# A change to a kernel

A Trainium2 kernel in raw Bass. Each change is traced through the code before it is run; then its result is given, and at the end why.

## The inputs

From the reference program:

~~~python
D_MODEL = 2048
BATCH = 1
SEQ = 256
DEPTH = 1
HEAD_DIM = 128
GRID_W = 64
Q_BLOCK = 128
A_Q_HEADS = 8
A_KV_HEADS = 2
A_GROUP = A_Q_HEADS // A_KV_HEADS
B_HEADS = 8
WIN_ROWS_MAX = 8
WIN_COLS = 16
A_WIDTH = A_Q_HEADS * HEAD_DIM
B_WIDTH = B_HEADS * HEAD_DIM
MIX_WIDTH = A_WIDTH + B_WIDTH
A_KV_WIDTH = A_KV_HEADS * HEAD_DIM
IN_WIDTH = A_WIDTH + 2 * A_KV_WIDTH + 3 * B_WIDTH
D_FF = 4 * D_MODEL
PLE_DIM = 256
ROPE_THETA = 10000.0
ROPE_AXIS_DIM = HEAD_DIM // 2
NORM_EPS = 1e-6
CTX_LEN = 256
D_CONV = D_MODEL // 2
CONV_WIDTH = 31
CONV_PAD = (CONV_WIDTH - 1) // 2
D_HGRN = D_MODEL // 2
HGRN_HEAD_DIM = 128
HGRN_HEADS = D_HGRN // HGRN_HEAD_DIM
HGRN_CHUNK = 64
D_FF_2 = 4 * D_MODEL
N_MOD = 6
EPS = 1e-6
D_IN = 5 * D_HGRN + 2 * D_CONV + 2 * D_MODEL
_drawn_inputs = setup_inputs
def setup_inputs(seed=0):
    out = dict(first_inputs(seed))
    for name, value in second_inputs(seed + 1).items():
        if name != "x":
            out[name + "_2"] = value
    return out
def setup_inputs(seed=0):
    import zlib
    import numpy as np
    out = dict(_drawn_inputs(seed))
    spreads = {}
    factors = {'q_norm': 3.73,
     'k_norm': 3.203,
     'pre_ple_norm': 5.635,
     'ctx_2': 8.0,
     'c_ctx_2': 8.0,
     'b_mod_2': 3.637,
     'norm_pre_mix_2': 5.952,
     'norm_post_mix_2': 7.9,
     'norm_pre_mlp_2': 6.643,
     'norm_post_mlp_2': 7.849,
     'conv_dw_b_2': 64.0,
     'conv_ln_g_2': 64.0,
     'conv_ln_b_2': 200.0,
     'hgrn_lb_logits_2': 8.0,
     'hgrn_norm_g_2': 8.0}
    for name, (base, spread) in spreads.items():
        noise = np.random.default_rng([zlib.crc32(name.encode()), seed]).standard_normal(out[name].shape)
        drawn = base * np.exp(spread * noise) if base else spread * noise
        out[name] = __import__('jax').numpy.asarray(drawn.astype(out[name].dtype))
    for name, factor in factors.items():
        out[name] = (out[name] * factor).astype(out[name].dtype)
    return out
~~~

## The kernel

This version passes the check below. Parts that the changes do not touch are left out, as marked.

~~~python
from contextlib import ExitStack
import numpy as np
import concourse.bass as bass
from concourse import mybir
ALU = mybir.AluOpType
ACT = mybir.ActivationFunctionType
F32 = mybir.dt.float32
F32R = mybir.dt.float32r
I8 = mybir.dt.int8
AX_X = mybir.AxisListType.X
P = 128
T = 256
TH = T // P
D = 2048
KT = D // P
NCH = 512
HD = 128
GRID = 64
ROWS = T // GRID
# ... lines 20 to 27 left out
DH = 1024
# ... lines 29 to 32 left out
NMOD = 6
# ... lines 34 to 49 left out
        _n += _rows
NCOL = _n
NCOL_MB = NCOL - 128
LB0 = COL["hgrn_lb_logits_2"]
# ... lines 54 to 60 stand in the diff
NORMS = ["norm0", "norm1", "norm2"] + MODS
POSTS = ["post0", "post1", "post2", "post3", "post4"]
ROOTS = ["norm0", "post0", "norm1", "normc", "post1", "norm2", "post2", "norm3", "post3", "norm4", "post4"]
RMS = {k: n for n, k in enumerate(ROOTS)}
WHOLE = {k: n for n, k in enumerate(("norm0", "norm1", "normc", "post1", "norm2"))}
def shape_constants():
# ... lines 67 to 84 left out
    split = []
    for m in LEVELS:
        first = np.array([b + i for b in range(0, P, 2 * m) for i in range(m)])
        mid = q // (2 * m) * (2 * m) + m
        second = q >= mid
        fwd = np.where(second, (j >= mid) & (j <= q), (j > q) & (j < mid))
        bwd = np.where(second, (j >= mid) & (j < q), (j >= q) & (j < mid))
# ... lines 92 to 103 stand in the diff
        masks.append((s // (2 * m) == tt // (2 * m)) & ((s % (2 * m) < m) != (tt % (2 * m) < m)))
    masks.append(s == tt)
    sums = np.concatenate([x.astype(np.float32) for x in sums], 1)
    masks = np.concatenate([x.astype(np.float32) for x in masks], 1)
    early = np.concatenate([rope, colmask], 1)
    return {"k_small": small, "k_early": np.ascontiguousarray(early),
            "k_sums": np.ascontiguousarray(sums), "k_masks": np.ascontiguousarray(masks)}
def build(nc, I, out):
    ctx = ExitStack()
    with ctx:
# ... lines 114 to 116 left out
        def at(name, shape, dt, offset):
            size = int(np.prod(shape[1:])) * (1 if dt == I8 else 4)
            assert offset + size <= limit, (name, offset + size, limit)
            return nc.alloc_sbuf_tensor_at(name, shape, dt, offset=offset)
# ... lines 121 to 125 left out
        def sem(name):
            return ctx.enter_context(nc.semaphore(name))
        K = 1024
# ... lines 129 to 137 left out
        hhi_at = cursor[0]
# ... lines 139 to 151 left out
        sums = sb("sums", [P, N_SUMS, P], F32)
        sums_r = at("sums_r", [P, N_SUMS, P], F32R, lev_at)
        masks = sb("masks", [P, len(LEVELS) + 1, P], I8)
        tcol_at = cursor[0]
# ... lines 156 to 196 left out
        bias_rows = nc.dram_tensor("bias_rows", (GRID, NB), F32, kind="Internal").ap()
        qkT = at("qkT", [P, 26, T], F32, hhi_at)
        prob = at("prob", [P, 2, TH, T], F32, hhi_at + 26 * K)
        probT = [at("probT0", [P, TH, T], F32, hhi_at + 30 * K), at("probT1", [P, TH, T], F32, work_at + 52 * K)]
        prob2 = at("prob2", [P, TH, T], F32, work_at + 54 * K)
        PB = [prob[:, 0], prob[:, 1], prob2[:]]
        gqk = at("gqk", [P, NA * HD], F32, hhi_at)
        g2 = at("g2", [P, 2, HD], F32, hhi_at + 14 * K)
        rota = at("rota", [P, 2, SET * HD], F32, hhi_at + 8 * K)
# ... lines 206 to 208 left out
        S0 = at("S0", [P, 2, DH], F32, work_at + 40 * K)
        lb = at("lb", [P, 2, DH], F32, work_at + 48 * K)
        mask_rows = at("mask_rows", [P, len(LEVELS) + 1, P], F32, xhi_at)
        rows5 = at("rows5", [P, 5, TH, DH], F32, work_at)
        RV, RF, RQ, RG = 0, 1, 3, 4
# ... lines 214 to 220 left out
        ulo = at("ulo", [P, HH, T], F32R, res_at + 8 * K)
        lnm = at("lnm", [P, T], F32, work_at + 56 * K)
        GW = NCH
# ... lines 224 to 230 stand in the diff
        cross = at("cross", [P, 2, 2, 2, P], F32, hlo_at + 4 * K)
        kD = at("kD", [P, 2, 2, T], F32, hlo_at + 8 * K)
        qD = at("qD", [P, 2, 2, T], F32, hlo_at + 12 * K)
        dec = [at("dec%d" % n, [P, 2, 4, 2 * TH, P // 2], F32, a + 8 * K) for n, a in enumerate((whi_at, wlo_at))]
# ... lines 235 to 240 left out
                return x.rearrange("p (r c) -> p r c", c=GRID)[:, :, a + off:GRID - b + off]
            return x[:, (a + off) * GRID:T + (off - b) * GRID]
        scratch = nc.dram_tensor("x_mid", (P, TH, D), F32, kind="Internal").ap()
# ... lines 244 to 257 stand in the diff
        TB = [4, 5]
        MB = 6
        landed = [sem(f"landed{i}") for i in range(NSLOT)]
        hi_done = sem("hi_done")
        lo_done = sem("lo_done")
        pe_done = sem("pe_done")
# ... lines 264 to 324 left out
        st_out = sem("st_out")
        spill = sem("spill")
        sums_in = sem("sums_in")
        sig_done = sem("sig_done")
# ... lines 329 to 335 stand in the diff
        lf_lo = sem("lf_lo")
        e_done = sem("e_done")
        d_done = sem("d_done")
        qk_done = sem("qk_done")
# ... lines 340 to 375 left out
        S = {}
# ... lines 377 to 407 left out
        plan = {}
# ... lines 409 to 477 left out
        def slots(table, first, n=8):
# ... lines 479 to 491 left out
        block = ctx.enter_context(nc.Block())
        @block.sync
        def _(sp):
# ... lines 495 to 497 left out
            def vector_loads(first, last):
                for gi, group in list(enumerate(VEC_GROUPS))[first:last]:
                    r = 0
                    for name, rows in group if gi else ():
                        dst = vecs[r:r + rows, gi, :]
# ... lines 503 to 508 left out
                        elif name in ("c_2", "c_ctx_2"):
                            src = I[name].rearrange("(b p) -> b p", p=ROWS_OF) if name == "c_ctx_2" else I[name][0].rearrange("(b p) -> b p", p=ROWS_OF)
                            dst = vecs[r:r + rows, gi, 0:ROWS_OF]
                        else:
                            src = I[name][0].rearrange("(b p) -> b p", p=P)
                        sp.dma_start(dst, src).then_inc(vec_in, 16)
                        r += rows
            def bias_rows_out():
                sp.dma_start(bias_rows, bass.AP(I["rel_pos_bias"].tensor, 0, [[0, GRID], [1, NB]])).then_inc(bias_copied, 16)
            def head_gains():
                for n, name in enumerate(("q_norm", "k_norm")):
                    sp.dma_start(g2[:, n], bass.AP(I[name].tensor, 0, [[0, P], [1, HD]])).then_inc(gqk_in, 16)
# ... lines 521 to 531 left out
            def bias_load(n):
# ... lines 533 to 535 left out
                dst = bm[GRID * (r % 2):GRID * (r % 2) + GRID, r // 2, h].rearrange("p (a b) -> p a b", a=ROWS)
                sp.dma_start(dst, src).then_inc(bias_in, 16)
# ... lines 538 to 552 left out
            def mod_load(q):
# ... lines 554 to 561 left out
                width = NMOD * D
# ... lines 563 to 608 left out
        def _(act):
            def split(p, s):
# ... lines 611 to 613 left out
                if not (isinstance(p, int) and p < NSLOT):
                    act.wait_ge(pe_done, p - (NSLOT - 1))
                nc.scalar.activation(whi[:, s % NSLOT], raw[:, s % NSLOT], ACT.Copy).then_inc(hi_done, 1)
            def chunk(p, evac=None, n=8, s=0, extra=(), held=0):
# ... lines 618 to 622 left out
                if evac:
                    act.wait_ge(pe_done, p + n)
# ... lines 625 to 631 left out
            def plain_high(k, g, gain, dst):
                t0 = TG[k][0]
                act.wait_ge(t_done, t0 + g + 1)
                for j in range(2):
                    ins = nc.scalar.activation(dst[:, 2 * g + j], ps[:, TB[(t0 + g) % 2], j * T:(j + 1) * T], ACT.Copy,
                                               scale=gain[:, 2 * g + j:2 * g + j + 1])
# ... lines 638 to 654 left out
            def c_repeated():
                act.wait_ge(vec_in, 16 * sum(len(g) for g in VEC_GROUPS[1:]))
                gi = [g[0][0] for g in VEC_GROUPS].index("c_2")
                nc.scalar.activation(c_part[:].rearrange("p (q j) -> p q j", j=STACK), vecs[:, gi, 0:ROWS_OF].unsqueeze(2).to_broadcast([P, ROWS_OF, STACK]),
                                     ACT.Copy).then_inc(c_exp, 1)
            def c_exps():
                act.wait_ge(vec_cols, 2)
                nc.scalar.activation(c_part[:], cols[:, COL["c_2"]:COL["c_2"] + 128], ACT.Exp, scale=-1.0).then_inc(c_exp, 1)
# ... lines 663 to 676 left out
            def evac_scaled(dst, col, g, k):
                def f():
                    act.wait_ge(rstd_done, RMS[k] + 1)
                    for th in range(TH):
                        ins = nc.scalar.activation(dst[:, th, bass.ds(col, NCH)], ps[:, bank(g) + th], ACT.Copy,
                                                   scale=stat[:, 8 + th:9 + th])
# ... lines 683 to 696 left out
            act.wait_ge(pe_done, plan["o"][0])
            t0 = TG["attention"][0]
            act.wait_ge(rope_done, 4)
            def turn_out(g):
                act.wait_ge(t_done, t0 + g + 1)
                nc.scalar.activation(qkT[:, 2 * g:2 * g + 2], ps[:, TB[(t0 + g) % 2]].rearrange("p (a b) -> p a b", a=2), ACT.Copy,
                                     scale=float(HD) ** -0.25).then_inc(t_free, 1)
# ... lines 704 to 719 left out
            def out_hi(i):
                act.wait_ge(o_done, i + 1)
                nc.scalar.activation(xhi[:, HEAD_KT[i]], ps[:, 6 + i % 2, 0:T], ACT.Copy).then_inc(o_hi, 1)
# ... lines 723 to 741 left out
            def p_high():
                t0 = TG["ple"][0]
                act.wait_ge(t_done, t0 + 1)
                nc.scalar.activation(hhi[:, 0:2], ps[:, TB[t0 % 2]].rearrange("p (a b) -> p a b", a=2), ACT.Copy).then_inc(t_hi, 1)
# ... lines 746 to 761 left out
            def mlp(k, u0, scale, extras):
                p0, g0 = plan[k]
                t0 = TG[k][0]
                for i in range(NSB):
                    for j, (kind, c) in enumerate(SEQ):
# ... lines 767 to 773 left out
                        def relu(c=c, i=i, g=g):
# ... lines 775 to 777 left out
                            for th in range(TH):
                                ins = nc.scalar.activation(rrow[:, th], ps[:, bank(g) + th], ACT.Relu,
                                                           scale=stat[:, 8 + th:9 + th] if scale else 1.0)
# ... lines 781 to 794 left out
            def context_scale():
                act.wait_ge(rstd_done, RMS["normc"] + 1)
                nc.scalar.activation(trow[:, 0], trow[:, 0], ACT.Copy, scale=stat[:, 8:9]).then_inc(S["xn", "normc"], 1)
            def mod_high(k, g, dst, gain, shift):
# ... lines 799 to 804 left out
                for j in range(2):
                    kt = 2 * g + j
                    ins = nc.scalar.activation(tcol[:, g % 2, j], ps[:, TB[(t0 + g) % 2], j * T:(j + 1) * T], ACT.Identity,
                                               scale=gain[:, kt:kt + 1], bias=shift[:, kt:kt + 1])
                ins.then_inc(t_free, 1)
                act.wait_ge(t_free, t0 + g + 1)
                nc.scalar.activation(dst[:, 2 * g:2 * g + 2], tcol[:, g % 2], ACT.Copy).then_inc(t_hi, 1)
# ... lines 812 to 825 left out
            def gate_row_in(n, dst):
# ... lines 827 to 829 left out
                act.dma_start(dst[:], row_scratch[n].partition_broadcast(P)).then_inc(gb_out, 16)
# ... lines 831 to 833 left out
            def sums_load():
                act.wait_ge(m_turned, n_mlp1_units)
                act.dma_start(sums[:].rearrange("p a b -> p (a b)"), I["k_sums"]).then_inc(sums_in, 16)
            def post1_gain():
                act.wait_ge(pe_done, plan["ctx"][0])
# ... lines 839 to 851 left out
            def ctx_decay(n):
                act.wait_ge(cs_done, n + 1)
                nc.scalar.activation(lfc[n // 2][:, :, n % 2 * NCH:(n % 2 + 1) * NCH], ps[:, TB[0]:TB[0] + 2], ACT.Exp).then_inc(cs_exp, 1)
# ... lines 855 to 861 stand in the diff
                    act.wait_ge(ss_done, 2 * WHOLE["norm2"] + 2)
                plain_high("norm2", g, gain2, hhi)
            ctx_slots = {1: post1_gain, 3: lambda: post1_square(0), 4: lambda: post1_square(1),
# ... lines 865 to 875 left out
            def gate_out(c, g):
# ... lines 877 to 880 left out
                for th in range(TH):
                    ins = nc.scalar.activation(sig[:, th], ps[:, bank(g) + th], ACT.Sigmoid, scale=stat[:, 8 + th:9 + th])
# ... lines 883 to 897 left out
            def first_row(k):
                act.wait_ge(rstd_done, RMS[k] + 1)
                nc.scalar.activation(xs[:, 0], res[:, 0], ACT.Copy, scale=stat[:, 8:9]).then_inc(S["xn", k], 1)
# ... lines 901 to 910 left out
            def mask_rows_in():
                act.wait_ge(pe_done, plan["x2"][0])
# ... lines 913 to 929 left out
            def gain_load(hg):
                if hg:
                    act.wait_ge(gain_done, hg)
                act.dma_start(ngain[:], I["hgrn_norm_g_2"][0, hg * GW:(hg + 1) * GW].partition_broadcast(P)).then_inc(ng_in, 16)
            def cast_sums():
                act.wait_ge(cs_done, 4)
                nc.scalar.activation(sums_r[:], sums[:], ACT.Copy).then_inc(sums_cast, 1)
# ... lines 937 to 966 left out
            def centre_taps(half):
                act.wait_ge(t_free, tu + 2 * half + 2)
                for ct in range(4 * half, 4 * half + 4):
                    w = COL["conv_dw_w_2a"] + TAPS // 2 * HH + ct
                    nc.scalar.activation(yT[:, ct], uT[:, ct], ACT.Identity, scale=cols[:, w:w + 1],
                                         bias=cols[:, COL["conv_dw_b_2"] + ct:COL["conv_dw_b_2"] + ct + 1]).then_inc(tap_done, 1)
            g1, b1 = (col(x, HH) for x in ("conv_ln_g_2", "conv_ln_b_2"))
            def ln_means():
                act.wait_ge(ln_sum, 1)
                nc.scalar.activation(lnm[:], ps[:, 6, 0:T], ACT.Copy, scale=1.0 / DH).then_inc(ln_mean, 1)
# ... lines 977 to 979 left out
            def ln_sigmoids(half):
                act.wait_ge(ln_norm, 1)
                for c in range(4 * half, 4 * half + 4):
                    nc.scalar.activation(ysq[:, c], yT[:, c], ACT.Sigmoid, bias=b1[:, c:c + 1], scale=g1[:, c:c + 1]).then_inc(ln_s, 1)
            def ln_affine(half):
                act.wait_ge(ln_s, HH)
                for c in range(4 * half, 4 * half + 4):
                    nc.scalar.activation(yT[:, c], yT[:, c], ACT.Identity, bias=b1[:, c:c + 1], scale=g1[:, c:c + 1]).then_inc(ln_z, 1)
            def ln_high():
                act.wait_ge(ln_u, 1)
                nc.scalar.activation(uhi[:], yT[:], ACT.Copy).then_inc(c_hi, 1)
            def log_forget(hg):
                if hg:
                    act.wait_ge(pe_done, plan["pw"][0])
                else:
                    act.wait_ge(conv_done, len(TAPS_OF))
                for d in range(2):
                    nc.scalar.activation(LF[hg][:, d], rows5[:, RF + d, :, hg * GW:(hg + 1) * GW], ACT.Ln).then_inc(lf_done, 1)
            def turned_rows(pair, j):
                t = 3 * pair + j
                act.wait_ge(kt_turned, t + 1)
                if t == 0:
                    act.wait_ge(ln_cent, 1)
                if pair >= 2:
# ... lines 1004 to 1011 stand in the diff
                c = pair % 2 * 2 * HD
                nc.scalar.activation(rows5r[:, RF:RF + 2, :, pair_cols(pair)], LF[pair // 2][:, :, :, c:c + 2 * HD], ACT.Copy)\
                    .then_inc(lf_hi, 1)
            early_slots = {0: lambda: centre_taps(0), 5: lambda: u_out(2), 6: lambda: u_out(3),
                           7: lambda: centre_taps(1), 41: ln_means, 43: lambda: log_forget(0), 44: ln_squares,
                           45: lambda: turned_rows(0, 0), 52: lambda: turned_rows(0, 1), 53: lambda: ln_sigmoids(0),
                           54: lambda: ln_sigmoids(1), 55: lambda: ln_affine(0), 56: lambda: ln_affine(1),
                           57: lambda: turned_rows(0, 2), 58: lambda: forget_high(0), 60: ln_high}
# ... lines 1020 to 1025 left out
            def exp_step(pair, k):
                kind, u, h = ESTEPS[k]
                e = pair * N_E + k
                b = EBANK[e % 2]
                act.wait_ge(e_done, e + 1)
                if kind == "level":
# ... lines 1032 to 1041 stand in the diff
                    src, dst = ps[:, b], qinit[:].rearrange("p h d c -> p (h d c)")
                nc.scalar.activation(dst, src, ACT.Exp).then_inc(d_done, 1)
            def far_queries(pair):
                m = pair * N_S + N_S - 1
                act.wait_ge(qk_done, m + 1)
# ... lines 1047 to 1049 left out
                for hh in range(2):
                    for d in range(2):
                        t = P - 1 if d == 0 else 0
                        ins = nc.scalar.activation(qfar[:, hh, d], qD[:, m % 2, hh, (1 - d) * P:(2 - d) * P], ACT.Copy,
                                                   scale=qinit[:, hh, d, t:t + 1])
                ins.then_inc(far_done, 1)
            def out_squares(pair):
# ... lines 1057 to 1059 left out
                for j in range(4):
                    c = (2 * pair + j % 2) * HD
                    ins = nc.scalar.activation(rows5[:, RQ, j // 2, c:c + HD], ps[:, 6, j * HD:(j + 1) * HD], ACT.Square,
                                               accum_out=stat[:, 40 + j:41 + j])
                ins.then_inc(on_sq, 1)
            def out_scaled(pair):
                act.wait_ge(on_rstd, pair + 1)
                for j in range(4):
                    c = (2 * pair + j % 2) * HD
                    ins = nc.scalar.activation(rows5[:, RQ, j // 2, c:c + HD], ps[:, 6, j * HD:(j + 1) * HD], ACT.Copy,
                                               scale=stat[:, 44 + j:45 + j])
                ins.then_inc(oc_done, 1)
            pw0 = plan["pw"][0]
            for k in range(4):
                exp_step(0, k)
            for pair in range(NPAIR):
# ... lines 1076 to 1093 stand in the diff
                    exp_step(pair + 1, 0)
                    exp_step(pair + 1, 1)
                else:
                    act.wait_ge(qk_done, pair * N_S + 7)
                    split(pw0 + 2, 2)
                far_queries(pair)
                if more:
                    exp_step(pair + 1, 2)
                if pair:
                    out_scaled(pair - 1)
                if more:
                    exp_step(pair + 1, 3)
            out_squares(NPAIR - 1)
            def o2_high(g):
                t0 = TG["o2"][0]
                act.wait_ge(t_done, t0 + g + 1)
                nc.scalar.activation(hhi[:, HH + 2 * g:HH + 2 * g + 2], ps[:, TB[(t0 + g) % 2]].rearrange("p (a b) -> p a b", a=2),
                                     ACT.Copy).then_inc(t_hi, 1)
            def y_high(g):
                t0 = TG["y"][0]
                act.wait_ge(t_done, t0 + g + 1)
                if g == 4:
                    act.wait_ge(pe_done, plan["wo2"][0])
                nc.scalar.activation(hhi[:, 2 * g:2 * g + 2], ps[:, TB[(t0 + g) % 2]].rearrange("p (a b) -> p a b", a=2), ACT.Copy)\
                    .then_inc(t_hi, 1)
            def reload_rows():
                act.wait_ge(pe_done, plan["ho"][0])
# ... lines 1121 to 1149 left out
            def norm4_row(c):
# ... lines 1151 to 1153 left out
                nc.scalar.activation(xs[:, 0, cs], res[:, 0, cs], ACT.Copy, scale=stat[:, 10:11]).then_inc(S["xn", "norm4"], 1)
# ... lines 1155 to 1181 left out
        def _(pe):
# ... lines 1183 to 1191 left out
            def chunk(p, g, hi, lo, n=8, s=0, par=None, inserts=None, tokens=None):
                par = g if par is None else par
                pe.wait_ge(acc_free, g + 1)
                for u in range(n):
# ... lines 1196 to 1214 left out
                    products(2, hi, wlo).then_inc(pe_done, 1)
            def last_chunk(p, g, hi, lo):
# ... lines 1217 to 1223 left out
                for u in range(8 - NSLOT):
# ... lines 1225 to 1231 left out
                    products(u, 1, 2, hi, wlo).then_inc(pe_done, 1)
# ... lines 1233 to 1239 left out
                for u in range(8 - NSLOT, 8):
                    products(u, 1, 0, hi, whi)
                    products(u, 1, 1, lo, whi)
                    products(u, 1, 2, hi, wlo).then_inc(pe_done, 1)
            def turn_vectors(first, last):
                c = sum(n for group in VEC_GROUPS[:first] for _, n in group)
                for gi, group in enumerate(VEC_GROUPS[first:last], first):
                    rows = sum(n for _, n in group)
                    dst = ps[:, MB, c:c + rows] if c < NCOL_MB else ps[:, 7, 0:rows]
# ... lines 1249 to 1341 left out
            def mod_turn(q):
                m, _, v = UNITS[q]
                if q == n_mlp1_units:
                    pe.wait_ge(kt_done, 3 * NPAIR)
# ... lines 1346 to 1410 left out
            def context_sums(n):
# ... lines 1412 to 1419 left out
                far = 0 if d == 0 else 1
# ... lines 1421 to 1425 left out
            def context_state(n):
                d = n // 2
                pe.wait_ge(cs_dec, n + 1)
                if n >= 2:
                    pe.wait_ge(st_out, n - 1)
# ... lines 1431 to 1471 left out
            looped("x2", 4, first=4)
# ... lines 1473 to 1497 left out
            def row_turn(pair, j):
                t = 3 * pair + j
                if t == 0:
                    pe.wait_ge(ln_mean, 1)
                else:
                    pe.wait_ge(kt_done, t)
# ... lines 1504 to 1510 stand in the diff
                        c = (2 * pair + hh) * HD
                        ins = nc.tensor.transpose(ps[:, 7 if pair else 6, hh * T + th * P:hh * T + (th + 1) * P],
                                                  rows5[:, row, th, c:c + HD], ident)
# ... lines 1514 to 1521 left out
            def sums_step(pair, k):
                kind, u, h = ESTEPS[k]
                e = pair * N_E + k
                b = EBANK[e % 2]
                if e >= 2:
                    pe.wait_ge(d_done, e - 1)
                elif e == 1:
                    pe.wait_ge(acc_free, plan["pw"][1] + 2)
                else:
                    pe.wait_ge(sums_cast, 1)
                    pe.wait_ge(t_free, TG["u"][0] + 4)
                if k == 0:
                    pe.wait_ge(lf_lo, pair + 1)
                def parts(hh, d, th):
                    c, c2 = (2 * pair + hh) * HD, (pair % 2 * 2 + hh) * HD
                    return rows5r[:, RF + d, th, c:c + HD], LFR[pair // 2][:, d, th, c2:c2 + HD]
                if kind == "level":
                    for th in range(TH):
                        out_of = ps[:, b + th].rearrange("p (l r c) -> p l r c", l=2, r=4)
                        for d in range(2):
                            m = sums_of(u, d, th)
                            for n, w in enumerate(parts(h, d, th)):
                                ins = nc.tensor.matmul(out_of[:, :, 0:4:3] if d == 0 else out_of[:, :, 1:3], w,
                                                       sums_r[:, m:m + 2].rearrange("p l (r c) -> p l r c", r=2), start=n == 0, stop=n == 1)
                else:
                    for hh in range(2):
                        for d in range(2):
                            for n, w in enumerate(parts(hh, d, d)):
                                ins = nc.tensor.matmul(ps[:, b, (2 * hh + d) * P:(2 * hh + d + 1) * P], w,
                                                       sums_r[:, (PRE_IN, SUF_IN)[d]], start=n == 0, stop=n == 1)
                ins.then_inc(e_done, 1)
            def score_step(pair, j):
                m = pair * N_S + j
                pe.wait_ge(qk_done, m + 1)
                if m >= 2:
                    pe.wait_ge(s_free, m - 1)
                o, k = ps[:, 2 + m % 2], kD[:, m % 2]
                q = qT[pair % 2] if SSTEPS[j] == "diag" else qD[:, m % 2]
                for hh in range(2):
                    for n in range(2):
                        t = 1 - n if SSTEPS[j] == "cross" else n
                        ins = nc.tensor.matmul(o[:, (2 * hh + n) * P:(2 * hh + n + 1) * P], k[:, hh, n * P:(n + 1) * P],
                                               q[:, hh, t * P:(t + 1) * P], start=True, stop=True)
                ins.then_inc(s_done, 1)
            def out_part(pair, n):
                if n == 0:
                    pe.wait_ge(init_done, pair + 1)
                    pe.wait_ge(s_free, (pair + 1) * N_S)
                    if pair:
                        pe.wait_ge(oc_done, pair)
                th, hh = n // 2, n % 2
                c = (2 * pair + hh) * HD
                o = ps[:, 6, (th * 2 + hh) * HD:(th * 2 + hh + 1) * HD]
                terms = [((qinit, qfar)[th][:, hh, 0], S0[:, 0, c:c + HD]),
                         ((qfar, qinit)[th][:, hh, 1], S0[:, 1, c:c + HD]),
                         (sc[:, pair % 2, hh, th], rows5[:, RV, th, c:c + HD]),
                         (cross[:, pair % 2, hh, 1 - th], rows5[:, RV, 1 - th, c:c + HD])]
# ... lines 1579 to 1582 left out
            for k in range(4):
                sums_step(0, k)
            for pair in range(NPAIR):
                more = pair + 1 < NPAIR
                score_step(pair, 0)
# ... lines 1588 to 1614 stand in the diff
                if more:
                    sums_step(pair + 1, 1)
                score_step(pair, 8)
                if more:
                    sums_step(pair + 1, 2)
                    sums_step(pair + 1, 3)
            for n in range(4):
                out_part(NPAIR - 1, n)
            def o2_turn(g):
                pe.wait_ge(on_done, g + 1)
                turn_pair(TG["o2"][0] + g, rows5[:, RQ], 2 * g)
# ... lines 1626 to 1628 left out
            p0, g0 = plan["pw"]
# ... lines 1630 to 1662 left out
        def _(dve):
# ... lines 1664 to 1668 left out
            def split(p, s):
# ... lines 1670 to 1674 left out
            def chunk(p, evac=None, n=8, s=0, extra=(), held=0):
# ... lines 1676 to 1680 left out
                if evac:
                    dve.wait_ge(pe_done, p + n)
# ... lines 1683 to 1941 left out
            def scaled_row(k, src, dst):
                dve.wait_ge(rstd_done, RMS[k] + 1)
                nc.vector.tensor_scalar(dst[:, 1], src[:, 1], stat[:, 9:10], None, ALU.mult).then_inc(S["xm", k], 1)
# ... lines 1945 to 2068 left out
            def forget_low(pair):
                dve.wait_ge(lf_hi, pair + 1)
                c = slice(pair % 2 * 2 * HD, (pair % 2 + 1) * 2 * HD)
                nc.vector.tensor_tensor(LFR[pair // 2][:, :, :, c], LF[pair // 2][:, :, :, c],
                                        rows5r[:, RF:RF + 2, :, pair_cols(pair)].bitcast(F32),
# ... lines 2074 to 2083 left out
            def decay_step(pair, j):
                m, kind = pair * N_S + j, SSTEPS[j]
                b = m % 2
                if m >= 2:
# ... lines 2088 to 2116 stand in the diff
                dve.wait_ge(s_done, m + 1)
                if m:
                    dve.wait_ge(s_free, m)
# ... lines 2120 to 2123 left out
                if kind == "diag":
                    ins = nc.vector.tensor_copy(to, b)
                elif kind == "cross":
                    ins = nc.vector.tensor_copy(cross[:, pair % 2].rearrange("p h d n -> p (h d) n"), b)
                else:
                    ins = nc.vector.copy_predicated(to, masks[:, LEVELS.index(kind)].unsqueeze(1).to_broadcast([P, 4, P]), b)
                ins.then_inc(s_free, 1)
            def first_queries(pair):
                dve.wait_ge(d_done, (pair + 1) * N_E)
                dve.wait_ge(far_done, pair + 1)
                nc.vector.tensor_tensor(qinit[:], qT[pair % 2][:].rearrange("p h (d c) -> p h d c", d=2), qinit[:], ALU.mult)\
# ... lines 2135 to 2138 left out
            def out_gated(pair):
                dve.wait_ge(oc_done, pair + 1)
                dve.wait_ge(gain_done, pair // 2 + 1)
                o = rows5[:, RQ, :, pair_cols(pair)]
                nc.vector.tensor_tensor(o, o, rows5[:, RG, :, pair_cols(pair)], ALU.mult).then_inc(on_done, 1)
            for pair in range(NPAIR):
                for j in range(N_S):
# ... lines 2146 to 2148 left out
                    elif pair:
                        keep_step(pair - 1, N_S - 1)
# ... lines 2151 to 2172 left out
            def gated_by(name, first, dst, extras, add_to=None):
                p0, g0 = plan[name]
                dve.wait_ge(acc_free, g0 + 2)
                for c in range(4):
                    def f(c=c):
                        s = slice(c * NCH, (c + 1) * NCH)
                        nc.vector.tensor_tensor(dst[:, :, s], ps[:, bank(g0 + c):bank(g0 + c) + 2], dst[:, :, s], ALU.mult).then_inc(acc_free, 1)
                        if add_to is not None:
                            dve.wait_ge(acc_free, g0 + c + 3)
                            nc.vector.tensor_tensor(add_to[:, :, s], add_to[:, :, s], dst[:, :, s], ALU.add).then_inc(merged, 1)
# ... lines 2183 to 2254 left out
            def last_half(th):
# ... lines 2256 to 2259 left out
                else:
                    dve.wait_ge(pe_done, n_pieces)
# ... lines 2262 to 2280 left out
        def _(pool):
# ... lines 2282 to 2319 left out
            context_keys(1)
            def gain_rows(hg):
                pool.wait_ge(ng_in, 16 * (hg + 1))
# ... lines 2323 to 2333 stand in the diff
                need()
                nc.gpsimd.tensor_tensor(dst, a, b, ALU.add).then_inc(ln_add, 1)
            n_first = sum(ct < HH // 2 for ct, _ in TAPS_OF)
            add_tiles(0, lambda: pool.wait_ge(conv_done, n_first), yT[:, 0:2], yT[:, 2:4], ysq[:, 0:2])
            add_tiles(1, lambda: pool.wait_ge(conv_done, len(TAPS_OF)), yT[:, 4:6], yT[:, 6:8], ysq[:, 2:4])
# ... lines 2339 to 2348 stand in the diff
            rstd("post3")
            pool.wait_ge(ms_done, RMS["norm4"] + 1)
            nc.gpsimd.tensor_tensor(stat[:, 10:12], stat[:, 4:6], stat[:, 64:66], ALU.pow).then_inc(rstd_done, 1)
# ... lines 2352 to 2363 left out
def kernel(**inputs):
# ... lines 2365 to 2369 left out
    I = {name: nc.dram_tensor(name, a.shape, mybir.dt.from_np(a.dtype), kind="ExternalInput").ap()
         for name, a in arrays.items()}
    out = nc.dram_tensor("out", (1, T, D), F32, kind="ExternalOutput").ap()
# ... lines 2373 to 2375 left out
~~~

## The check

Each version is built for the chip and then run in the instruction-level simulator with its race detector on. The run must end, and the outputs must be finite and agree with the reference within bounds. A version can fail by a data race, a semaphore race, a deadlock, NaN or inf, wrong values, a read of memory that it has not written, or a refusal by the build. The simulator fills memory that was never written with NaN and refuses most reads of bytes that still belong to an earlier tile. The race detector takes semaphore waits and drains, with what follows from them, as order. Queue order serves between TensorE's matmuls and transposes, except in the row-tile case below; on another engine it does not order a compute instruction's write after an earlier compute instruction's read, whatever the distance. It also counts as data races, when nothing orders them, two engines on one PSUM bank and 32-partition quadrant, reads included; two matmuls from different row tiles of one tiling mode into one bank and quadrant; and two Pool instructions in which different Q7 cores both read or both write the same 16 partitions, the cores being counted from each operand's start partition. A wait on an engine's compute instruction covers its earlier compute instructions. Most reads of SBUF or PSUM bytes last written under another tensor's name are refused, padding included.

## Change 1, to the kernel above

~~~diff
--- before.py
+++ after.py
@@ -54,7 +54,8 @@
 STACK = 4
 ROWS_OF = P // STACK
 LEVELS = [64, 32, 16, 8, 4, 2, 1]
-N_SUMS = 2 * (len(LEVELS) - 1) + 8
+SUMMED = 5
+N_SUMS = 2 * (SUMMED - 1) + 8
 NHEAD = B_H + A_Q
 HEAD_KT = [A_Q + h for h in range(B_H)] + list(range(A_Q))
 MODS = ["normc", "norm3", "norm4"]
@@ -92,12 +93,12 @@
         split.append((fwd[:, np.concatenate([first, first + m])], bwd[:, np.concatenate([first + m, first])]))
     pre_in, suf_ex, suf_in, pre_ex = (np.broadcast_to(x, (P, P)) for x in (j <= q, j > q, j >= q, j < q))
     sums = []
-    for a in range(0, len(LEVELS) - 1, 2):
+    for a in range(0, SUMMED - 1, 2):
         for d in range(2):
             sums += [split[a][d], split[a + 1][d]]
     for d, cross in enumerate(((suf_ex, pre_in), (suf_in, pre_ex))):
         for th in range(TH):
-            sums += [split[-1][d], cross[th]]
+            sums += [split[SUMMED - 1][d], cross[th]]
     s, tt = j, q
     masks = []
     for m in LEVELS:
@@ -224,7 +225,7 @@
         LF = [at("lf0", [P, 2, TH, GW], F32, work_at + 48 * K), at("lf1", [P, 2, TH, GW], F32, hhi_at)]
         LFR = [at("lf0r", [P, 2, TH, GW], F32R, work_at + 48 * K), at("lf1r", [P, 2, TH, GW], F32R, hhi_at)]
         qT = [at("qT0", [P, 2, T], F32, work_at + 56 * K), at("qT1", [P, 2, T], F32, hhi_at + 8 * K)]
-        kT = [at("kT0", [P, 2, 2, T], F32, tcol_at), at("kT1", [P, 2, 2, T], F32, hhi_at + 10 * K)]
+        fT = [at("fT0", [P, 2, T, 2], F32, tcol_at), at("fT1", [P, 2, T, 2], F32, hhi_at + 10 * K)]
         qinit = at("qinit", [P, 2, 2, P], F32, hhi_at + 14 * K)
         qfar = at("qfar", [P, 2, 2, P], F32, ngain_at)
         sc = at("sc", [P, 2, 2, TH, P], F32, hlo_at)
@@ -244,14 +245,15 @@
         row_scratch = nc.dram_tensor("row_columns", (3, D), F32, kind="Internal").ap()
         e_scratch = nc.dram_tensor("e_mid", (P, TH, D), F32, kind="Internal").ap()
         NPAIR = HH // 2
-        ESTEPS = [("level", u, h) for u in range(4) for h in range(2)] + [("init", 0, 0)]
-        SSTEPS = ["diag"] + LEVELS + ["cross"]
+        N_U = 3
+        ESTEPS = [("level", u, h) for u in range(N_U) for h in range(2)] + [("init", 0, 0)]
+        SSTEPS = ["diag", 1, 2] + LEVELS[:SUMMED] + ["cross"]
         N_E, N_S = len(ESTEPS), len(SSTEPS)
-        PRE_IN, SUF_EX, SUF_IN, PRE_EX = (12 + 2 * k + 1 for k in (1, 0, 2, 3))
+        PRE_IN, SUF_EX, SUF_IN, PRE_EX = (8 + 2 * k + 1 for k in (1, 0, 2, 3))
         def sums_of(u, d, th):
-            return 2 * (2 * u + d) if u < 3 else 12 + 2 * (2 * d + th)
+            return 2 * (2 * u + d) if u < N_U - 1 else 8 + 2 * (2 * d + th)
         def level_of(j):
-            return (j - 1) // 2, (j - 1) % 2
+            return (j - 3) // 2, (j - 3) % 2
         def pair_cols(pair):
             return slice(2 * pair * HD, 2 * (pair + 1) * HD)
         ps = ctx.enter_context(nc.psum_tensor("ps", [P, 8, NCH], F32))
@@ -329,7 +331,6 @@
         x_f = sem("x_f")
         u_done = sem("u_done")
         lf_done = sem("lf_done")
-        k_done = sem("k_done")
         kt_turned = sem("kt_turned")
         kt_done = sem("kt_done")
         lf_hi = sem("lf_hi")
@@ -855,7 +856,7 @@
             def state_out(d):
                 for n in (2 * d, 2 * d + 1):
                     act.wait_ge(st_done, 2 * d + 2)
-                    nc.scalar.activation(S0[:, d, n % 2 * NCH:(n % 2 + 1) * NCH], ps[:, 6 + n % 2], ACT.Copy).then_inc(st_out, 1)
+                    nc.scalar.activation(S0[:, d, n % 2 * NCH:(n % 2 + 1) * NCH], ps[:, 6 + n % 2], ACT.Copy, scale=-1.0).then_inc(st_out, 1)
             gain2 = col("pre_ple_norm")
             def norm2_high(g):
                 if g == 0:
@@ -1004,8 +1005,9 @@
                     act.wait_ge(qk_done, (pair - 1) * N_S)
                     act.wait_ge(s_done, (pair - 2) * N_S + 1)
                     act.wait_ge(init_done, pair - 1)
-                dst = qT[pair % 2][:] if j == 0 else kT[pair % 2][:, j - 1]
-                nc.scalar.activation(dst, ps[:, 7 if pair else 6].rearrange("p (a b) -> p a b", a=2), ACT.Copy).then_inc(kt_done, 1)
+                dst = qT[pair % 2][:] if j == 0 else fT[pair % 2][:, :, :, j - 1]
+                nc.scalar.activation(dst, ps[:, 7 if pair else 6].rearrange("p (a b) -> p a b", a=2), ACT.Copy, scale=1.0 if j else -1.0)\
+                    .then_inc(kt_done, 1)
             def forget_high(pair):
                 act.wait_ge(kt_done, 3 * pair + 3)
                 act.wait_ge(lf_done, 2 * (pair // 2) + 2)
@@ -1032,10 +1034,10 @@
                     if pair == 0 and u < 2:
                         act.wait_ge(pe_done, plan["pw"][0])
                     elif h == 0:
-                        before = (pair, u - 2) if u >= 2 else (pair - 1, u + 2)
-                        act.wait_ge(qk_done, before[0] * N_S + 2 * before[1] + 3)
+                        before = divmod(N_U * pair + u - 2, N_U)
+                        act.wait_ge(qk_done, before[0] * N_S + 2 * before[1] + 5)
                     src = ps[:, b:b + 2].rearrange("p t (l c) -> p t l c", c=P // 2)
-                    dst = dec[u % 2][:].rearrange("p l r k c -> p k (l r) c")[:, 2 * h:2 * h + 2]
+                    dst = dec[(N_U * pair + u) % 2][:].rearrange("p l r k c -> p k (l r) c")[:, 2 * h:2 * h + 2]
                 else:
                     if pair:
                         act.wait_ge(o2_done, pair)
@@ -1076,18 +1078,15 @@
                 more = pair + 1 < NPAIR
                 if more:
                     turned_rows(pair + 1, 0)
+                    turned_rows(pair + 1, 1)
                 exp_step(pair, 4)
-                if more:
-                    turned_rows(pair + 1, 1)
-                exp_step(pair, 5)
                 if more:
                     turned_rows(pair + 1, 2)
                     forget_high(pair + 1)
-                exp_step(pair, 6)
-                exp_step(pair, 7)
+                exp_step(pair, 5)
                 if pair == 0:
                     log_forget(1)
-                exp_step(pair, 8)
+                exp_step(pair, 6)
                 if pair:
                     out_squares(pair - 1)
                 if more:
@@ -1504,7 +1503,7 @@
                 if t == 3:
                     pe.wait_ge(ln_norm, 1)
                 if j:
-                    pe.wait_ge(k_done, 2 * (pair // 2) + j)
+                    pe.wait_ge(x_f, 4)
                 row = (RQ, RF, RF + 1)[j]
                 for hh in range(2):
                     for th in range(TH):
@@ -1588,27 +1587,26 @@
                 if more:
                     row_turn(pair + 1, 0)
                 score_step(pair, 1)
-                sums_step(pair, 4)
                 if more:
                     row_turn(pair + 1, 1)
                 score_step(pair, 2)
-                sums_step(pair, 5)
+                sums_step(pair, 4)
                 if more:
                     row_turn(pair + 1, 2)
                 score_step(pair, 3)
-                sums_step(pair, 6)
+                sums_step(pair, 5)
                 if pair:
                     out_part(pair - 1, 0)
                 score_step(pair, 4)
-                sums_step(pair, 7)
                 if pair:
                     out_part(pair - 1, 1)
+                score_step(pair, 5)
+                sums_step(pair, 6)
+                if pair:
                     out_part(pair - 1, 2)
-                score_step(pair, 5)
+                score_step(pair, 6)
                 if pair:
                     out_part(pair - 1, 3)
-                sums_step(pair, 8)
-                score_step(pair, 6)
                 if more:
                     sums_step(pair + 1, 0)
                 score_step(pair, 7)
@@ -2088,29 +2086,50 @@
                     dve.wait_ge(s_done, m - 1)
                 if pair and j == 1:
                     dve.wait_ge(far_done, pair)
-                q, k = qT[pair % 2], kT[pair % 2]
+                q, f = qT[pair % 2], fT[pair % 2]
+                def gates(first, block, second):
+                    return bass.AP(f, first, [[4 * T, P], [2 * block, 2 * T // block], [second, 2]])
                 if kind == "diag":
                     dve.wait_ge(kt_done, 3 * pair + 3)
-                    nc.vector.tensor_tensor(kD[:, b], k[:, 0], k[:, 1], ALU.add).then_inc(qk_done, 1)
+                    nc.vector.scalar_tensor_tensor(out=kD[:, b], in0=f[:, :, :, 0], scalar=-2.0, in1=f[:, :, :, 1], op0=ALU.add, op1=ALU.add)\
+                        .then_inc(qk_done, 1)
+                    return
+                if kind == 1:
+                    twos = lambda x: x.rearrange("p h (i s) -> p (h i) s", s=2)
+                    nc.vector.tensor_scalar(twos(kD[:, b]), gates(0, 2, 3), -1.0, None, ALU.add)
+                    nc.vector.tensor_tensor(twos(qD[:, b]), twos(q[:]), gates(1, 2, 1), ALU.mult).then_inc(qk_done, 1)
+                    return
+                if kind == 2:
+                    fours = lambda x: x.rearrange("p h (i s) -> p (h i) s", s=4)
+                    kd, qd = fours(kD[:, b]), fours(qD[:, b])
+                    nc.vector.tensor_scalar(kd[:, :, 1:3], gates(2, 4, 3), -1.0, None, ALU.add)
+                    nc.vector.scalar_tensor_tensor(out=kd[:, :, 0:4:3], in0=gates(0, 4, 7), scalar=-1.0, in1=gates(2, 4, 3), op0=ALU.add, op1=ALU.mult)
+                    nc.vector.tensor_tensor(qd[:, :, 1:3], fours(q[:])[:, :, 1:3], gates(3, 4, 1), ALU.mult)
+                    dve.wait_ge(qk_done, m)
+                    nc.vector.tensor_tensor(qd[:, :, 0:4:3], fours(qD[:, 1 - b])[:, :, 0:4:3], gates(3, 4, 1), ALU.mult).then_inc(qk_done, 1)
                     return
                 u, l = level_of(j)
                 dve.wait_ge(d_done, pair * N_E + 2 * u + 2)
-                e = dec[u % 2]
+                e = dec[(N_U * pair + u) % 2]
                 if kind == "cross":
                     halves = e[:, l].rearrange("p r (h t) c -> p h t r c", t=TH)
                     two = lambda x: x.rearrange("p h (a c) -> p h a c", a=2)
                     for d in range(2):
                         far, near = slice(d * P, (d + 1) * P), slice((1 - d) * P, (2 - d) * P)
                         planes = (lambda t: halves[:, :, t, 0:4:3]) if d == 0 else (lambda t: halves[:, :, t, 1:3])
-                        nc.vector.tensor_tensor(two(kD[:, b, :, far]), two(k[:, d, :, far]), planes(d), ALU.mult)
+                        for hh in range(2):
+                            nc.vector.scalar_tensor_tensor(out=two(kD[:, b, :, far])[:, hh], in0=two(f[:, :, far, d])[:, hh], scalar=-1.0,
+                                                           in1=planes(d)[:, hh], op0=ALU.add, op1=ALU.mult)
                         ins = nc.vector.tensor_tensor(two(qD[:, b, :, near]), two(q[:, :, near]), planes(1 - d), ALU.mult)
                     ins.then_inc(qk_done, 1)
                     return
                 width = 2 * TH * P // 2
                 decays = lambda first: bass.AP(e, (4 * l + first) * width, [[8 * width, P], [kind, width // kind], [width, 2], [1, kind]])
                 blocks = lambda x: x.rearrange("p h (b s i) -> p (h b) s i", s=2, i=kind)
-                keys = bass.AP(k, 0, [[4 * T, P], [2 * kind, width // kind], [2 * T + kind, 2], [1, kind]])
-                nc.vector.tensor_tensor(blocks(kD[:, b]), keys, decays(0), ALU.mult)
+                for side in range(2):
+                    keys = bass.AP(f, side * (2 * kind + 1), [[4 * T, P], [4 * kind, width // kind], [2, kind]])
+                    nc.vector.scalar_tensor_tensor(out=blocks(kD[:, b])[:, :, side], in0=keys, scalar=-1.0, in1=decays(0)[:, :, side],
+                                                   op0=ALU.add, op1=ALU.mult)
                 nc.vector.tensor_tensor(blocks(qD[:, b]), blocks(q[:]), decays(2), ALU.mult).then_inc(qk_done, 1)
             def keep_step(pair, j):
                 m, kind = pair * N_S + j, SSTEPS[j]
@@ -2323,11 +2342,6 @@
                 pool.wait_ge(acc_free, plan["x2"][1] + 8 + hg + 3)
                 g = rows5[:, RG, :, hg * GW:(hg + 1) * GW]
                 nc.gpsimd.tensor_tensor(g, g, ngain[:].unsqueeze(1).to_broadcast([P, TH, GW]), ALU.mult).then_inc(gain_done, 1)
-            def keys(hg):
-                for d in range(2):
-                    pool.wait_ge(lf_done, 2 * hg + d + 1)
-                    f = rows5[:, RF + d, :, hg * GW:(hg + 1) * GW]
-                    nc.gpsimd.tensor_scalar(f, f, -1.0, 1.0, ALU.mult, ALU.add).then_inc(k_done, 1)
             gain_rows(0)
             gain_rows(1)
             def add_tiles(n, need, a, b, dst):
@@ -2339,10 +2353,8 @@
             add_tiles(2, lambda: pool.wait_ge(ln_add, 2), ysq[:, 0:2], ysq[:, 2:4], ysq[:, 0:2])
             add_tiles(3, lambda: pool.wait_ge(ln_sq, 1), ysq[:, 0:4], ysq[:, 4:8], ysq[:, 0:4])
             add_tiles(4, lambda: pool.wait_ge(ln_add, 4), ysq[:, 0:2], ysq[:, 2:4], ysq[:, 0:2])
-            keys(0)
             pool.wait_ge(ln_ms, 1)
             nc.gpsimd.tensor_tensor(stat[:, 50:52], stat[:, 48:50], stat[:, 64:66], ALU.pow).then_inc(ln_pow, 1)
-            keys(1)
             for pair in range(NPAIR):
                 pool.wait_ge(on_ms, pair + 1)
                 nc.gpsimd.tensor_tensor(stat[:, 44:48], stat[:, 40:44], stat[:, 64:68], ALU.pow).then_inc(on_rstd, 1)
~~~

### Trace

1. Hunks in order.
- `SUMMED = 5`; `N_SUMS` falls from 20 to 16.
- `shape_constants`: split sums only for the first five levels.
- `kT` becomes `fT`, [P, 2, T, 2], same places and bytes.
- `ESTEPS`, `SSTEPS`, `PRE_IN` etc., `sums_of` and `level_of` are renumbered.
- `k_done` is dropped.
- `state_out`: scale -1.
- `turned_rows`: q scaled by -1, f into interleaved `fT`.
- `exp_step`: new `before` and `dec` parity.
- ACT and PE pair loops are reordered.
- `row_turn` waits `x_f` 4 instead of `k_done`.
- `decay_step`: steps 1 and 2 built from gates; other keys fused as (f-1)*decay.
- Pool `keys` is removed.

2. Table indices. `a` runs 0, 2 and gives 8 planes; the cross part gives 8 more, 16 = `N_SUMS`. Planes 9, 11, 13, 15 hold suf_ex, pre_in, suf_in, pre_ex. `PRE_IN` = 8+2+1 = 11, `SUF_EX` = 9, `SUF_IN` = 13, `PRE_EX` = 15. `sums_of(2, d, th)` = 8+2(2d+th). Units are (64,32), (16,8), (4,cross); `level_of(3)` = (0,0) and `level_of(8)` = (2,1). All agree.

3. Signs. Keys are now f-1, the negative of 1-f, and q is negated, so scores keep their sign. `diag` gives f0-2+f1, the negative of the old sum. `qinit` and `qfar` carry -q and multiply `S0`, which is negated. The products cancel.

4. Level 1 by hand. `gates(0, 2, 3)` reads 4i and 4i+3: forward f at t=2i, backward f at 2i+1, the keys wanted. `gates(1, 2, 1)` reads 4i+1 and 4i+2: backward f at 2i, forward f at 2i+1, the decays the old table gave. The last i is 255, so the last byte pair is at 1023 of 4T = 1024 elements. In bounds.

5. Level 2 by hand, block 0..3. Keys 1 and 2 have no decay: 8i+2, 8i+5 are f0[1], f1[2]. Keys 0 and 3 read 0 and 7, times f0[1] and f1[2]: right. Queries 1 and 2 take 3 and 4, f1[1] and f0[2]: right. Queries 0 and 3 take level 1's q·f1[0] and q·f0[3], times f1[1] and f0[2]: right. They come from `fours(qD[:, 1 - b])`, written by VectorE in the step before. Is that read ordered after its write? `dve.wait_ge(qk_done, m)` with m = 2 in pair 0 is met only by step 1's increment. The Trainium skill's Vector engine page says AWS's compiler treats a same-engine read after write as needing a semaphore, and this is it.

6. The other side of that new read: who next writes `qD[:, 1 - b]`? Pair 0: step 2 has m = 2, b = 0, and reads `qD[:, 1]` in its last instruction, raising `qk_done` to 3. Step 3 (level 64) has m = 3, b = 1, and writes `blocks(qD[:, b])` = `qD[:, 1]`, including columns 0 and 3 of each block. Before this change VectorE never read `qD`, so this write-after-read pair on VectorE is new.
Waits in between: step 3 has `dve.wait_ge(s_done, m - 1)`, value 2, met by score step 1, which itself waits `qk_done` 2 only. Then `dve.wait_ge(d_done, pair * N_E + 2 * u + 2)`, value 2, met by `exp_step(0, 1)`, issued before the pair loop. `keep_step(pair, 1)`, if it sits between, waits `s_done` 2 and `s_free` 1. None of these follows from step 2's last instruction; only something after `qk_done` 3 would. The two key instructions of step 3 lie between, but the check does not take distance as order for a write after a read on VectorE.

7. Could another wait cover it? Lines 2146-2148 and 2151-2172 are left out. A `forget_low(pair + 1)` between steps 2 and 3 would wait `lf_hi`, which follows `row_turn(pair + 1, 2)`, which follows `score_step(pair, 2)`, which waits `qk_done` 3. Such a turn exists in pairs 0 to 2 only. In the last pair `more` is false and there is no such turn. There m = 29 and 30: step 3 waits `s_done` 29 (score step 1) and `d_done` 23, from `exp_step(3, 1)`, issued in the previous pair's iteration. `exp_step(3, 0)` waits for divmod(7, 3) = (2, 1), `qk_done` 2·9+7 = 25, below the 30 needed. `out_gated` waits `oc_done`; `out_scaled(2)` comes in pair 3 only after `far_queries(3)`, which waits for all of pair 3's steps, so it cannot stand there. `first_queries(2)` waits `d_done` 21 and `far_done` 3, both from the previous pair. The printed lines thus leave the last pair open.

8. `kD` and `qD` against TensorE: `s_done` m-1 covers the reader two steps back. `qD` against `far_queries`: N_S = 9, so pair p's step 8 and pair p+1's step 1 share parity, and `far_done` is waited for at j = 1. Those are covered.

9. `dec` reuse. Unit U = 3·pair+u uses buffer U%2, and `before` is unit U-2. For pair 1, u = 0: (0, 1), `qk_done` 7, which is step 6, that unit's last. For pair 0, u = 2: (0, 0), `qk_done` 5, which is step 4. Correct.

10. Progress. `exp_step(pair, 4)` needs `sums_step(pair, 4)`, after score step 2, and `qk_done` 5, which needs `s_done` 3. Score step 3 follows; `sums_step(pair, 5)` needs `d_done` only up to exp 3; `sums_step(pair, 6)` needs exp 4. `turned_rows(pair + 1, 1)` needs a turn after score step 1. No cycle among the printed waits.

11. Removed `keys`. `rows5` RF now stays f until `forget_high` overwrites a pair's columns as `rows5r`, after `kt_done` 3·pair+3 and `lf_done`; so the turns and the `Ln` have read them first. Increments of `x_f` are in lines left out. `fT` is filled by turns 1 and 2 and read after `kt_done` 3·pair+3; its refill waits `qk_done` (pair-1)·N_S.

12. Operands: the fused instructions take two SBUF tensors from partition 0 with an immediate, so the Vector page's quadrant hang does not arise. The cross keys are split per head, leaving two free dimensions or fewer.

13. Weighing: values, indices, space and progress hold. The one fault is step 6's VectorE write of `qD` at level 64 after level 2's VectorE read of the same bytes, with no wait on `qk_done` m+1 between. The detector would be expected to report it. The remaining doubt is a wait in the lines left out. Forecast: a data race on `qD`.

Verdict before the run: it fails with a data race (chance of passing: 14 in 100).

### Result

The version failed with a data race.

~~~text
RaceCondition: Single-core race (core 0)
WRITE(qD_137) without proper synchronization with prior op READ(hlo_55) which is PE instruction #8022, but this WRITE is only synchronized with PE instructions through #8005.
Prior Instruction I-15428 :  PE Matmult out=[dt.float32@ps_set:[[4096, 128], [1, 512]]] in=[dt.float32r@whi_50_set+3072:[[4096, 128], [1, 512]], dt.float32r@hlo_55_set+3584:[[4096, 128], [1, 128]]] start_tensor_calc=False stop_tensor_calc=False tile_size=(128, 128) tile_position=(0, 0) 
Current Instruction I-24204 : DVE TensorTensor out=[dt.float32@qD_137_set+512:[[1024, 128], [1, 512]]] in=[dt.float32@qT0_128_set:[[512, 128], [1, 512]], dt.float32@fT0_130_set+1:[[1024, 128], [4, 256], [1, 2]]] op=AluOpType.mult  update:S[qk_done]++1
~~~

## Trying a fix

VectorE writes `qD` at element 512, so `qD[:, 1]`, from `fT0` and `qT0`: pair 0, step 1. PE #8022 reads `hlo` at element 3584, 14 KiB into the region both share. VectorE is ordered only through #8005. Before, step 1 was level 64; its `d_done` 2 followed `exp_step`'s wait for `plan["pw"][0]`. The new `if kind == 1:` branch returns before any `d_done` wait, and the diag's `kt_done` 3 likely follows a turn set among the last weight pieces. A repair must put the end of those pieces before the write; waiting `pe_done` directly does so without delaying step 1 for unused decays. Separately, step 6's `qD` write after read has no wait between steps 2 and 3 in the printed lines; step 3 needs `qk_done` m.

~~~diff
--- before.py
+++ after.py
@@ -2096,4 +2096,6 @@
                     return
                 if kind == 1:
+                    if pair == 0:
+                        dve.wait_ge(pe_done, plan["pw"][0])
                     twos = lambda x: x.rearrange("p h (i s) -> p (h i) s", s=2)
                     nc.vector.tensor_scalar(twos(kD[:, b]), gates(0, 2, 3), -1.0, None, ALU.add)
@@ -2110,4 +2112,6 @@
                     return
                 u, l = level_of(j)
+                if j == 3:
+                    dve.wait_ge(qk_done, m)
                 dve.wait_ge(d_done, pair * N_E + 2 * u + 2)
                 e = dec[(N_U * pair + u) % 2]
~~~

The `pe_done` wait restores, at the same place in VectorE's order, what `d_done` 2 used to carry, so it should add no deadlock. PE finishes those pieces before the pair loop, and later `pe_done` increments follow the counted ones. The `qk_done` wait counts only earlier VectorE steps and closes the `qD` reuse in every pair. What remains is a fault behind this one, such as another order lost with `k_done` or the moved steps in left-out lines. Chance of passing: 80 in 100.

The patched version passed the check.

The run shows that the simulator finds no order missing once the two waits stand; the patched version was not run on a chip. The `pe_done` wait cures the reported race. No run left out the `qk_done` wait alone, so its need is not shown by a run. It could also stand just before step 3's `qD` write, since VectorE does not read `kD` and the key writes do not need it. The diag's `kt_done` order was a guess at left-out lines.

## Why change 1 failed

The deciding rule is in the message: the write needs synchronization with the earlier PE read. Before the change, VectorE's first `qD` write came behind `act.wait_ge(pe_done, plan["pw"][0])` by way of `d_done`; `m >= 2` skips `s_done` there. The Trainium skill's architecture page calls unsynced access by independent engines to the same memory a real hazard, so a chip could feed overwritten `hlo` to the matmul. Not run.

The trace in hindsight. The forecast outcome, a data race on `qD`, was reached by another cause. Step 6 decided it, on VectorE's `qD` reuse between levels 2 and 64; the message names TensorE's read of `hlo`. The patched version's `if j == 3: dve.wait_ge(qk_done, m)` supplies the order that step 6 found missing. By the printed lines and the check's rule for a write after a read on VectorE, that second fault was there too, unless a left-out line ordered it; no run shows it alone. Step 7 could not settle those left-out lines.

Step 4 is wrong in the words "byte pair": 1023 is the index of one fp32 element. Its bound holds.

Step 8 is false in "Those are covered". `s_done` m-1 does cover the score step two steps back, but with m = 1 there is no such step and the `m >= 2` test skips the wait, while the earlier TensorE reader reads under the name `hlo`.

Step 13 is false: "The one fault is step 6's". The level-1 write at m = 1 races first.

To carry over. When a step is replaced by one that no longer reads a buffer, list what its dropped wait also ordered, here the last TensorE reads of the older tensor at the same address. Check the first trip, where reuse waits are skipped.
